# Loading two weight tiles of each layer's first feed-forward body ahead of the head slots

A Trainium2 kernel in raw Bass, reviewed for correctness before it was run.

## The reference

~~~python
import math
import jax, jax.numpy as jnp
from jax import lax
import numpy as np
D_MODEL = 2048
BATCH = 1
SEQ = 256
DEPTH = 2
HEAD_DIM = 64
EPS = 1e-6
NEG = -1e30
A_WIDTH = D_MODEL // 2
A_BLOCKS = 16
A_BLOCK = A_WIDTH // A_BLOCKS
CONV_WIDTH = 4
RG_C = 8.0
B_HEADS = (D_MODEL // 2) // HEAD_DIM
B_WIDTH = B_HEADS * HEAD_DIM
DILATION_PAIRS = ((128, 1), (512, 4), (2048, 16))
EVEN_IN = 2 * A_WIDTH + 3 * B_WIDTH
EVEN_MIX = A_WIDTH + B_WIDTH
C_HEADS = D_MODEL // (2 * HEAD_DIM)
C_QK = HEAD_DIM
C_V = 2 * HEAD_DIM
ODD_IN = C_HEADS * (4 * C_QK + C_V)
ODD_MIX = C_HEADS * C_V
Q_BLOCK = 128
ROPE_THETA = 500000.0
ROT_DIM = HEAD_DIM // 4
D_FF = -(-8 * D_MODEL // (3 * 256)) * 256
N_EVEN = (DEPTH + 1) // 2
N_ODD = DEPTH // 2
kernel_name = "hybrid_rglru_dilated_diffattn_encoder"
def rms_norm(x, g):
    xf = x.astype(jnp.float32)
    y = xf * lax.rsqrt(jnp.mean(xf * xf, axis=-1, keepdims=True) + EPS)
    return (y * g.astype(jnp.float32)).astype(x.dtype)
def rope_tables(seq):
    pos = jnp.arange(seq, dtype=jnp.float32)
    inv = ROPE_THETA ** (-jnp.arange(0, ROT_DIM, 2, dtype=jnp.float32) / ROT_DIM)
    ang = pos[:, None] * inv[None, :]
    return jnp.cos(ang), jnp.sin(ang)
def apply_partial_rope(x, cos, sin):
    half = ROT_DIM // 2
    shp = (1, x.shape[1]) + (1,) * (x.ndim - 3) + (half,)
    c = cos.reshape(shp)
    s = sin.reshape(shp)
    x1 = x[..., :half].astype(jnp.float32)
    x2 = x[..., half:ROT_DIM].astype(jnp.float32)
    return jnp.concatenate([x1 * c - x2 * s, x2 * c + x1 * s,
                            x[..., ROT_DIM:].astype(jnp.float32)], axis=-1)
def _lin_combine(left, right):
    a_l, b_l = left
    a_r, b_r = right
    return a_l * a_r, a_r * b_l + b_r
def linear_scan(a, u, reverse):
    _, h = lax.associative_scan(_lin_combine, (a, u), reverse=reverse, axis=1)
    return h
def bidirectional_rglru(xc, w_r, b_r, w_i, b_i, lam):
    bsz, seq, _ = xc.shape
    xf = xc.astype(jnp.float32)
    xb = xf.reshape(bsz, seq, A_BLOCKS, A_BLOCK)
    r = jax.nn.sigmoid(jnp.einsum('bsne,dnef->dbsnf', xb, w_r.astype(jnp.float32)).reshape(2, bsz, seq, A_WIDTH)
                       + b_r.astype(jnp.float32)[:, None, None, :])
    i = jax.nn.sigmoid(jnp.einsum('bsne,dnef->dbsnf', xb, w_i.astype(jnp.float32)).reshape(2, bsz, seq, A_WIDTH)
                       + b_i.astype(jnp.float32)[:, None, None, :])
    log_a = -RG_C * r * jax.nn.softplus(-lam.astype(jnp.float32))[:, None, None, :]
    a = jnp.exp(log_a)
    u = jnp.sqrt(jnp.maximum(-jnp.expm1(2.0 * log_a), 0.0)) * (i * xf[None])
    h_fwd = linear_scan(a[0], u[0], reverse=False)
    h_bwd = linear_scan(a[1], u[1], reverse=True)
    return h_fwd + h_bwd
def dilated_branch(q, k, v, window, dilation):
    bsz, seq, nh, dh = q.shape
    half = window // (2 * dilation)
    blk = half
    L = seq // dilation
    nb = -(-L // blk)
    pad = nb * blk - L
    def by_residue(t):
        return t.reshape(bsz, L, dilation, nh, dh).transpose(0, 2, 1, 3, 4)
    def neighbours(t):
        tp = jnp.pad(t, ((0, 0), (0, 0), (blk, pad + blk), (0, 0), (0, 0)))
        tp = tp.reshape(bsz, dilation, nb + 2, blk, nh, dh)
        return jnp.concatenate([tp[:, :, :-2], tp[:, :, 1:-1], tp[:, :, 2:]], axis=3)
    qb = jnp.pad(by_residue(q), ((0, 0), (0, 0), (0, pad), (0, 0), (0, 0)))
    qb = qb.reshape(bsz, dilation, nb, blk, nh, dh)
    kb = neighbours(by_residue(k))
    vb = neighbours(by_residue(v))
    s = jnp.einsum('bdnqhe,bdnkhe->bdnhqk', qb, kb)
    rel = jnp.arange(3 * blk)[None, :] - blk - jnp.arange(blk)[:, None]
    band = jnp.abs(rel) <= half
    key_u = jnp.arange(nb)[:, None] * blk - blk + jnp.arange(3 * blk)[None, :]
    inrange = (key_u >= 0) & (key_u < L)
    valid = band[None, :, :] & inrange[:, None, :]
    s = jnp.where(valid[None, None, :, None, :, :], s, NEG)
    m = jnp.max(s, axis=-1, keepdims=True)
    p = jnp.exp(s - m)
    den = jnp.sum(p, axis=-1, keepdims=True)
    o = jnp.einsum('bdnhqk,bdnkhe->bdnqhe', p, vb) / den.transpose(0, 1, 2, 4, 3, 5)
    lse = (m + jnp.log(den))[..., 0].transpose(0, 1, 2, 4, 3)
    def back(t):
        t = t.reshape((bsz, dilation, nb * blk) + t.shape[4:])[:, :, :L]
        t = jnp.swapaxes(t, 1, 2)
        return t.reshape((bsz, seq) + t.shape[3:])
    return back(o), back(lse)
def dilated_mixture_attention(q, k, v):
    outs, lses = [], []
    for window, dilation in DILATION_PAIRS:
        o, l = dilated_branch(q, k, v, window, dilation)
        outs.append(o)
        lses.append(l)
    wts = jax.nn.softmax(jnp.stack(lses, axis=0), axis=0)
    return jnp.sum(wts[..., None] * jnp.stack(outs, axis=0), axis=0)
def even_mixer(h, w_in, conv_w, conv_b, w_r, b_r, w_i, b_i, lam, w_out, cos, sin):
    bsz, seq, _ = h.shape
    z = h @ w_in
    o1, o2, o3, o4 = A_WIDTH, 2 * A_WIDTH, 2 * A_WIDTH + B_WIDTH, 2 * A_WIDTH + 2 * B_WIDTH
    gate, xr, q, k, v = z[..., :o1], z[..., o1:o2], z[..., o2:o3], z[..., o3:o4], z[..., o4:]
    xc = lax.conv_general_dilated(
        xr, conv_w[:, None, :], window_strides=(1,),
        padding=[(CONV_WIDTH // 2, CONV_WIDTH - 1 - CONV_WIDTH // 2)],
        dimension_numbers=('NWC', 'WIO', 'NWC'), feature_group_count=A_WIDTH) + conv_b
    y_a = bidirectional_rglru(xc, w_r, b_r, w_i, b_i, lam) * jax.nn.gelu(gate.astype(jnp.float32))
    q = apply_partial_rope(q.reshape(bsz, seq, B_HEADS, HEAD_DIM), cos, sin) * (HEAD_DIM ** -0.5)
    k = apply_partial_rope(k.reshape(bsz, seq, B_HEADS, HEAD_DIM), cos, sin)
    v = v.reshape(bsz, seq, B_HEADS, HEAD_DIM).astype(jnp.float32)
    y_b = dilated_mixture_attention(q, k, v).reshape(bsz, seq, B_WIDTH)
    y = jnp.concatenate([y_a, y_b], axis=-1).astype(w_out.dtype)
    return y @ w_out
def diff_attention_mixer(h, w_in, lq1, lk1, lq2, lk2, subln, w_out, lam_init, cos, sin):
    bsz, seq, _ = h.shape
    z = h @ w_in
    qk_w = C_HEADS * 2 * C_QK
    q = z[..., :qk_w].reshape(bsz, seq, C_HEADS, 2, C_QK)
    k = z[..., qk_w:2 * qk_w].reshape(bsz, seq, C_HEADS, 2, C_QK)
    v = z[..., 2 * qk_w:].reshape(bsz, seq, C_HEADS, C_V).astype(jnp.float32)
    q = apply_partial_rope(q, cos, sin) * (C_QK ** -0.5)
    k = apply_partial_rope(k, cos, sin)
    f32 = jnp.float32
    lam = (jnp.exp(jnp.sum(lq1.astype(f32) * lk1.astype(f32)))
           - jnp.exp(jnp.sum(lq2.astype(f32) * lk2.astype(f32))) + lam_init)
    nq = seq // Q_BLOCK
    qb = jnp.swapaxes(q.reshape(bsz, nq, Q_BLOCK, C_HEADS, 2, C_QK), 0, 1)
    def block(qblk):
        s = jnp.einsum('bqhje,bkhje->bhjqk', qblk, k)
        p = jax.nn.softmax(s, axis=-1)
        att = p[:, :, 0] - lam * p[:, :, 1]
        return jnp.einsum('bhqk,bkhe->bqhe', att, v)
    o = jnp.swapaxes(lax.map(block, qb), 0, 1).reshape(bsz, seq, C_HEADS, C_V)
    o = rms_norm(o, subln) * (1.0 - lam_init)
    return o.reshape(bsz, seq, ODD_MIX).astype(w_out.dtype) @ w_out
def swiglu(h, w_gate, w_up, w_down):
    return (jax.nn.silu(h @ w_gate) * (h @ w_up)) @ w_down
def setup_inputs(seed: int = 0) -> dict:
    key = jax.random.key(seed)
    ks = iter(jax.random.split(key, 40))
    def nrm(shape, scale):
        return jax.random.normal(next(ks), shape, jnp.float32) * scale
    def gain(shape):
        return 1.0 + nrm(shape, 0.02)
    x = nrm((BATCH, SEQ, D_MODEL), 1.0)
    norm_mix_pre = gain((DEPTH, D_MODEL))
    norm_mix_post = gain((DEPTH, D_MODEL))
    norm_ffn_pre = gain((DEPTH, D_MODEL))
    norm_ffn_post = gain((DEPTH, D_MODEL))
    ev_w_in = nrm((N_EVEN, D_MODEL, EVEN_IN), D_MODEL ** -0.5)
    ev_conv_w = nrm((N_EVEN, CONV_WIDTH, A_WIDTH), CONV_WIDTH ** -0.5)
    ev_conv_b = nrm((N_EVEN, A_WIDTH), 0.02)
    ev_w_r = nrm((N_EVEN, 2, A_BLOCKS, A_BLOCK, A_BLOCK), A_BLOCK ** -0.5)
    ev_b_r = nrm((N_EVEN, 2, A_WIDTH), 0.02)
    ev_w_i = nrm((N_EVEN, 2, A_BLOCKS, A_BLOCK, A_BLOCK), A_BLOCK ** -0.5)
    ev_b_i = nrm((N_EVEN, 2, A_WIDTH), 0.02)
    a_c = jax.random.uniform(next(ks), (N_EVEN, 2, A_WIDTH), jnp.float32, 0.9, 0.999)
    base = a_c ** (1.0 / RG_C)
    ev_lam = jnp.log(base) - jnp.log1p(-base)
    ev_w_out = nrm((N_EVEN, EVEN_MIX, D_MODEL), EVEN_MIX ** -0.5)
    od_w_in = nrm((N_ODD, D_MODEL, ODD_IN), D_MODEL ** -0.5)
    od_lam_q1 = nrm((N_ODD, C_QK), 0.1)
    od_lam_k1 = nrm((N_ODD, C_QK), 0.1)
    od_lam_q2 = nrm((N_ODD, C_QK), 0.1)
    od_lam_k2 = nrm((N_ODD, C_QK), 0.1)
    od_subln = gain((N_ODD, C_V))
    od_w_out = nrm((N_ODD, ODD_MIX, D_MODEL), ODD_MIX ** -0.5)
    ffn_w_gate = nrm((DEPTH, D_MODEL, D_FF), D_MODEL ** -0.5)
    ffn_w_up = nrm((DEPTH, D_MODEL, D_FF), D_MODEL ** -0.5)
    ffn_w_down = nrm((DEPTH, D_FF, D_MODEL), D_FF ** -0.5)
    return {"x": x, "norm_mix_pre": norm_mix_pre, "norm_mix_post": norm_mix_post,
            "norm_ffn_pre": norm_ffn_pre, "norm_ffn_post": norm_ffn_post,
            "ev_w_in": ev_w_in, "ev_conv_w": ev_conv_w, "ev_conv_b": ev_conv_b,
            "ev_w_r": ev_w_r, "ev_b_r": ev_b_r, "ev_w_i": ev_w_i, "ev_b_i": ev_b_i,
            "ev_lam": ev_lam, "ev_w_out": ev_w_out,
            "od_w_in": od_w_in, "od_lam_q1": od_lam_q1, "od_lam_k1": od_lam_k1,
            "od_lam_q2": od_lam_q2, "od_lam_k2": od_lam_k2, "od_subln": od_subln,
            "od_w_out": od_w_out,
            "ffn_w_gate": ffn_w_gate, "ffn_w_up": ffn_w_up, "ffn_w_down": ffn_w_down}
def reference(x, norm_mix_pre, norm_mix_post, norm_ffn_pre, norm_ffn_post,
              ev_w_in, ev_conv_w, ev_conv_b, ev_w_r, ev_b_r, ev_w_i, ev_b_i, ev_lam, ev_w_out,
              od_w_in, od_lam_q1, od_lam_k1, od_lam_q2, od_lam_k2, od_subln, od_w_out,
              ffn_w_gate, ffn_w_up, ffn_w_down):
    seq = x.shape[1]
    cos, sin = rope_tables(seq)
    for layer in range(DEPTH):
        h = rms_norm(x, norm_mix_pre[layer])
        j = layer // 2
        if layer % 2 == 0:
            m = even_mixer(h, ev_w_in[j], ev_conv_w[j], ev_conv_b[j], ev_w_r[j], ev_b_r[j],
                           ev_w_i[j], ev_b_i[j], ev_lam[j], ev_w_out[j], cos, sin)
        else:
            lam_init = 0.8 - 0.6 * math.exp(-0.3 * layer)
            m = diff_attention_mixer(h, od_w_in[j], od_lam_q1[j], od_lam_k1[j], od_lam_q2[j],
                                     od_lam_k2[j], od_subln[j], od_w_out[j], lam_init, cos, sin)
        x = x + rms_norm(m.astype(x.dtype), norm_mix_post[layer])
        h = rms_norm(x, norm_ffn_pre[layer])
        f = swiglu(h, ffn_w_gate[layer], ffn_w_up[layer], ffn_w_down[layer])
        x = x + rms_norm(f.astype(x.dtype), norm_ffn_post[layer])
    return x
_drawn_inputs = setup_inputs
def setup_inputs(seed=0):
    import zlib
    import numpy as np
    out = dict(_drawn_inputs(seed))
    spreads = {}
    factors = {'norm_ffn_post': 3.466,
     'ev_b_r': 8.0,
     'ev_b_i': 8.0,
     'od_lam_k2': 3.777,
     'od_subln': 40.896,
     'od_lam_k1': 3.431}
    for name, (base, spread) in spreads.items():
        noise = np.random.default_rng([zlib.crc32(name.encode()), seed]).standard_normal(out[name].shape)
        drawn = base * np.exp(spread * noise) if base else spread * noise
        out[name] = __import__('jax').numpy.asarray(drawn.astype(out[name].dtype))
    for name, factor in factors.items():
        out[name] = (out[name] * factor).astype(out[name].dtype)
    return out
~~~

## The kernel before

This version passed the check below.

Parts that the change does not touch are left out, as marked.

~~~python
import math
from contextlib import ExitStack
import numpy as np
import concourse.bass as bass
from concourse import mybir
F32 = mybir.dt.float32
F32R = mybir.dt.float32r
BF16 = mybir.dt.bfloat16
ALU = mybir.AluOpType
ACT = mybir.ActivationFunctionType
AX = mybir.AxisListType
P = 128
T = 256
NT = T // P
D = 2048
KC = 512
KT = KC // P
NC = D // KC
EPS = 1e-6
NEG = -1e30
HD = 64
SCALE = HD ** -0.5
ROT = HD // 4
AW = D // 2
AT = AW // P
CONV = 4
DFF = -(-8 * D // (3 * 256)) * 256
NF = DFF // KC
CV = 2 * HD
LAM_INIT = 0.8 - 0.6 * math.exp(-0.3)
SCRATCH = 1024
RAW, HI, LO = 3, 4, 3
BLOCK_RAW = 5
HI_LEAD, LO_LEAD = 3, 2
PAR_SLOT = 6
RG_FIRST = 8
WARM_UP = 5
TILE_UNITS = 3
RG_X = 6
KEYS_SLOT = ((20, 31), (4,))
XP = T + CONV - 1
PAR = 3 * 2 * AT + (CONV + 1) * AT
C_LAM, C_BR, C_BI, C_CW, C_CB = 0, 2 * AT, 4 * AT, 6 * AT, 6 * AT + CONV * AT
HEADS_OF_GROUP = 8
SERIES = 9
class Task:
    def __init__(self, kind, b=0, layer=None, slot=None, passes=(0, 3), src=None, what=None, g=0, t=0, c=0, i=0,
                 n=0, u=0, s=0, head=0, head_free=0, v_group=0, evac=None):
        self.kind, self.b, self.layer = kind, b, layer
        self.slot, self.passes = slot, passes
        self.src, self.what = src, what
        self.g, self.t, self.c, self.i = g, t, c, i
        self.n, self.u, self.s = n, u, s
        self.head, self.head_free, self.v_group, self.evac = head, head_free, v_group, evac
        self.rope = 0
        self.hi = self.e = self.m = self.stat = self.sq = self.update = self.gained = None
        self.prev_pt = self.tok_free = self.stage_free = None
class Slot:
    def __init__(self, u, kg, n, first, last, w, cb=0, region="h", layer=0):
        self.u, self.n, self.first, self.last, self.layer = u, n, first, last, layer
        self.w, self.kg, self.cb, self.lhs = w, kg, cb, (region, kg)
        self.recurrent = w == "ev_out" and kg < 2
        self.adds, self.starts = w in ("ev_out", "od_out", "down"), w != "down" and kg == 0
        self.pre, self.early, self.mid, self.post = [], [], [], []
        self.b = self.block_e = self.block_m = None
ENTRIES = ("P1", "P5", "P3", "P6", "g2", "P2", "P7", "P4", "u3", "g3", "u2", "d0", "d1", "d2", "d3")
LOADS = ("u1", "u0", "g0", "g2", "g1", "u3", "g3", "u2", "d0", "d1", "d3", "d2")
FORMS = ("P5", "P6", "P7", "P4")
SUMS = ("S2", "S3")
PLAIN = {"P1": "g0", "P2": "g1", "P3": "u1"}
class Body:
    def __init__(self, layer, j, index, u, n, e, m, n_head):
        self.layer, self.j, self.index, self.first = layer, j, index, j == 0
        self.base, self.e, self.m = u, e, m
        self.u = {name: u + i for i, name in enumerate(ENTRIES)}
        if self.first:
            self.u["P1"] = u - 1
        self.up, self.gate, self.down = n, n + 1, n + 2
        self.head_up, self.next = n_head + 1, None
        self.form = {name: len(FORMS) * index + i + 1 for i, name in enumerate(FORMS)}
        self.sum = {name: len(SUMS) * index + i + 1 for i, name in enumerate(SUMS)}
class Part:
    def __init__(self, layer=0, tasks=None, bodies=None, tail=None):
        self.layer, self.tasks, self.bodies, self.tail = layer, tasks, bodies, tail
class Tail:
    def __init__(self, e, m):
        self.e, self.m = e, m
def ahead(u, lead):
    return u + 1 + min(lead, 1 + max(u, 0) // 2)
class Plan:
    def __init__(self):
        self.u = self.n = self.e = self.m = self.heads = self.ropes = 0
        self.stats = self.squares = self.updates = self.xm = 0
        self.y_gains, self.y_counts = {"pool": 0, "dve": 0}, {}
        self.source = {}
        self.ready, self.read, self.pt, self.parts = {}, {}, {}, []
        self.stat, self.update, self.squared, self.y_gained = {}, {}, {}, {}
        self.bodies = 0
        self.place, self.formed, self.heads_of = {}, {}, []
    def slot(self, w, kg, n, first, last, **where):
        self.u += 1
        return Slot(self.u - 1, kg, n, first, last, w, **where)
def mixer_slots(plan, layer):
    slots, evacs, b = [], {}, 2 * layer
    def unit(w, kg, cb, region, first, last):
        slots.append(plan.slot(w, kg, plan.n, first, last, cb=cb, region=region, layer=layer))
        plan.n += last
    if layer == 0:
        order = ([("xr", g, 2 + g) for g in range(2)] + [("gate", g, g) for g in range(2)]
                 + [(w, g, 4 + 2 * i + g) for g in range(2) for i, w in enumerate("qkv")])
        groups, w_in, w_out = 2, "ev_in", "ev_out"
    else:
        order = [(w, g, 4 * i + g) for g in range(4) for i, w in enumerate("qkv")]
        groups, w_in, w_out = 4, "od_in", "od_out"
    def put(slot, front=False, **what):
        task = Task(layer=layer, b=b, **what)
        slots[slot].post.insert(0, task) if front else slots[slot].post.append(task)
        return task
    if layer == 0:
# ... lines 120 to 122 left out
        plan.n += 2
    for i, (what, g, cb) in enumerate(order):
        if layer == 0 and i < 2:
            s = len(slots) - 2 + i
# ... lines 127 to 191 left out
def half(slot, t, after_high=(), after_low=()):
    if not after_high and not after_low:
        return [Task("half", slot=slot, t=t)]
    high, low, rest = (Task("half", slot=slot, t=t, passes=(j, j + 1)) for j in range(3))
    return [high, *after_high, low, *after_low, rest]
def hi(u):
    return Task("hi", u=u)
def lo(u):
    return Task("lo", u=u)
def add_output(slot, t):
    return [Task("add_output", slot=slot, t=t)] if slot.adds else []
def run(slots):
    tasks = []
    for s in slots:
        tasks += s.pre + half(s, 0) + s.early
        tasks += [hi(u) for u in range(max(TILE_UNITS, ahead(s.u - 1, HI_LEAD)), ahead(s.u, HI_LEAD))]
        tasks += [lo(u) for u in range(max(TILE_UNITS, ahead(s.u - 1, LO_LEAD)), ahead(s.u, LO_LEAD))]
        tasks += add_output(s, 0) + s.mid + half(s, 1) + add_output(s, 1) + s.post
    return tasks
def head_end(slots, body):
    def left(name):
        return Task("sums", 2 * body.layer + 1, body.layer, what=name)
    def ahead_of(slot, before, lead):
        return range(ahead(before, lead), min(ahead(slot.u, lead), body.u["P5"]))
    tasks, before = [], slots[0].u - 1
    for i, s in enumerate(slots):
        if i == len(slots) - 1:
            tasks.append(Task("first_product", src=body))
        tasks += half(s, 0)
        tasks += [hi(u) for u in ahead_of(s, before, HI_LEAD)] + [lo(u) for u in ahead_of(s, before, LO_LEAD)]
        before = s.u
        if i == len(slots) - 2:
            tasks += [left("S1"), left("S3"), left("S2"), left("S4")]
        if i == len(slots) - 1:
            tasks += [Task("form", src=body, what="P5"), hi(body.u["P5"]), lo(body.u["P5"])]
        tasks += half(s, 1) + s.post
    return tasks
def boundary_tasks(b):
    return (lambda c, t: Task("update", b, c=c, t=t), lambda c, t: Task("T", b, src="x", g=c, t=t),
            lambda c, t: Task("square", b, c=c, t=t))
def first_boundary(slots):
    square = boundary_tasks(0)[2]
    for c, s in ((2, 3), (3, 4)):
        slots[s].early += [Task("input_T", c=c), Task("input_lo", c=c)]
    slots[3].early.append(Task("load_parameters"))
    slots[4].early += [square(c, t) for c in range(2) for t in range(NT)]
    slots[5].early += [Task("input", c=c) for c in range(NC)]
    slots[5].early.append(Task("rms_x", 0))
    tile_units = [Task("tile_unit", slot=slot, u=slot.u) for slot in slots[:TILE_UNITS]]
    tasks = [task for task in run(slots) if not (task.kind == "half" and task.slot.u < TILE_UNITS)]
    def place(kind, u):
        return next(i for i, task in enumerate(tasks) if task.kind == kind and task.u == u)
# ... lines 244 to 248 left out
def y_tasks(b):
    return (lambda slot, t: Task("add_output", slot=slot, t=t), lambda slot, t: Task("y_square", b, slot=slot, t=t),
            lambda t: Task("rms_y", b, t=t), lambda c, t, engine="pool": Task("y_gain", b, c=c, t=t, what=engine))
def boundary(b, before, after):
    update, turn, square = boundary_tasks(b)
# ... lines 254 to 256 left out
    u = s0.u
    tasks = [hi(u + 3)] + half(s0, 0) + [lo(u + 2)] + half(s1, 0) + half(s0, 1, [add(s1, 0), add(s0, 0)])
    tasks += [hi(u + 4), y_square(s1, 0)] + half(s2, 0, [lo(u + 3)]) + [add(s2, 0), y_square(s0, 0), add(s0, 1)]
    tasks += half(s1, 1) + half(s3, 0)
    tasks += [add(s1, 1), lo(u + 4), y_square(s2, 0), y_gain(1, 0), y_square(s0, 1), add(s3, 0), y_square(s1, 1), y_gain(0, 0), y_gain(1, 1, "dve"), y_gain(0, 1, "dve")]
    tasks += half(s2, 1, [y_square(s3, 0)]) + [rms_y(0), add(s2, 1), update(0, 0), hi(u + 5), y_square(s2, 1)]
    tasks += half(s3, 1)
# ... lines 264 to 347 left out
def make_plan():
    plan, before = Plan(), None
    for layer in range(2):
# ... lines 351 to 382 left out
        for t in range(NT):
            plan.read["tok", t] = plan.e - NT + t
        before = [plan.slot("down", 0, plan.n - NC + cb, True, True, cb=cb, region="y", layer=layer) for cb in range(NC)]
        for slot in before:
            slot.block_e, slot.block_m = plan.e - NT, plan.m - NT
    tasks = last_boundary(4, before)
    number(plan, tasks)
    plan.parts.append(Part(tasks=tasks))
    place_loads(plan)
    return plan
class Place:
    def __init__(self, buf, count, free):
        self.buf, self.count, self.free = buf, count, free
def place_loads(plan):
    count, free, age = [0] * BLOCK_RAW, [()] * BLOCK_RAW, list(range(BLOCK_RAW))
    order = 0
    def take(key, buffers, released):
        nonlocal order
        buf = min(buffers, key=lambda i: age[i])
        count[buf] += 1
        plan.place[key] = Place(buf, count[buf], free[buf])
        free[buf] = released
        order += 1
        age[buf] = BLOCK_RAW + order
    age[3:] = [-2, -1]
    for part in plan.parts:
        for task in part.tasks or ():
            if task.kind == "tile_unit" or task.kind == "half" and task.t == 0 and task.passes[0] == 0:
                take(task.slot.u, range(RAW), (("lo", task.slot.u + 1),))
        for body in part.bodies or ():
            lo_of = {name: ("lo", u + 1) for name, u in body.u.items()}
            form_of = {name: ("form", n) for name, n in body.form.items()}
            released = {"g0": (lo_of["P4"],), "u0": (lo_of["P7"],), "u1": (lo_of["P3"], form_of["P7"]),
                        "g1": (lo_of["P2"], form_of["P4"])}
            for name in LOADS:
                take((body.index, name), range(BLOCK_RAW), released.get(name) or (lo_of[name],))
            for name in FORMS:
                plan.formed[body.u[name]] = body.form[name]
            for name in ENTRIES:
                weight = {"P4": "g0", "P5": "g0", "P6": "g0", "P7": "u0"}.get(name) or PLAIN.get(name, name)
                plan.place[body.u[name]] = plan.place[body.index, weight]
def trunk(nc, x, norm_mix_pre, norm_mix_post, norm_ffn_pre, norm_ffn_post,
          ev_w_in, ev_conv_w, ev_conv_b, ev_w_r, ev_b_r, ev_w_i, ev_b_i, ev_lam, ev_w_out,
          od_w_in, od_lam_q1, od_lam_k1, od_lam_q2, od_lam_k2, od_subln, od_w_out,
          ffn_w_gate, ffn_w_up, ffn_w_down, log_count, rope, identity, pre_T, x_T, out):
    plan = make_plan()
    weights = {"ev_in": [ev_w_in[0]], "ev_out": [ev_w_out[0]], "od_in": [None, od_w_in[0]],
               "od_out": [None, od_w_out[0]], "gate": ffn_w_gate, "up": ffn_w_up, "down": ffn_w_down}
    x_rows = x[0].rearrange("(t p) d -> p t d", p=P)
    out_rows = out[0].rearrange("(t p) d -> p t d", p=P)
    with ExitStack() as ctx:
        def sb(name, shape, dt=F32):
            return ctx.enter_context(nc.sbuf_tensor(name, shape, dt))
        def sem(name):
            return ctx.enter_context(nc.semaphore(name))
        raw = [sb(f"raw{i}", [P, KT, KC]) for i in range(RAW)]
        w_hi = [sb(f"w_hi{i}", [P, KT, KC], F32R) for i in range(HI)]
        w_lo = [sb(f"w_lo{i}", [P, KT, KC], F32R) for i in range(LO)]
        xs = sb("xs", [P, NT, D])
        yacc = sb("yacc", [P, NT, D])
# ... lines 443 to 445 left out
        y_lo = sb("y_lo", [P, 2 * KT, T], F32R)
        tok = sb("tok", [P, NT, KC])
        stage = sb("stage", [P, NT, KC])
        gx = sb("gx", [P, max(AT * XP, D)])
        gq = sb("gq", [P, D])
# ... lines 451 to 458 left out
        sub_gain = sb("sub_gain", [P, CV])
        junk = sb("junk", [P, KC], BF16)
        par = sb("par", [P, PAR])
        rot = sb("rot", [P, 2, KC // HD, ROT])
# ... lines 463 to 468 left out
        with ExitStack() as attention:
            vb = [attention.enter_context(nc.sbuf_tensor(f"vb{i}", [P, NT, KC], F32)) for i in range(2)]
# ... lines 471 to 503 left out
        acc = [[ctx.enter_context(nc.psum_tensor(f"acc{i}{t}", [P, KC], F32)) for t in range(NT)] for i in range(2)]
        tp = [ctx.enter_context(nc.psum_tensor(f"tp{i}", [P, KT, P], F32)) for i in range(2)]
        sc = ctx.enter_context(nc.psum_tensor("sc", [P, 2, T], F32))
        pv = ctx.enter_context(nc.psum_tensor("pv", [P, 2, T], F32))
# ... lines 508 to 582 left out
        LEFT = ("S1", "S3", "S2", "S4")
        spare_of = {"S1": spare[0], "S3": spare[3], "S2": spare[2], "S4": spare[1]}
        RG_ACT, RG_DECAY, RG_SCAN, RG_OUT = 8, 2, 5, 2
        PREP = 25
# ... lines 587 to 599 left out
        def wait_last(eng, body, column, t):
            name = last_of(column, t)
            eng.wait_ge(unit_done if t or name[0] == "P" else half_done, body.u[name] + 1)
        def operand(lhs, hi, k, t):
            region, kg = lhs
# ... lines 605 to 619 left out
        def _(sp):
            def load_tiles(u, src):
                for k in range(KT):
                    sp.dma_start(raw[u][:, k, :], src[k * P:(k + 1) * P, :]).then_inc(first_landed[u][k] if k < KT - 1 else landed[u], 16)
            def load(key, src):
                place = plan.place[key]
                for what, value in place.free:
                    sp.wait_ge(lo_done if what == "lo" else form_done, value)
                sp.dma_start(raw[place.buf][:, :, :], src.rearrange("(k p) n -> p k n", p=P)).then_inc(landed[place.buf], 16)
            def input_chunk(c):
                cols = slice(c * KC, (c + 1) * KC)
                sp.dma_start(xs[:, :, cols], x_rows[:, :, cols]).then_inc(x_in[c], 16)
            def input_T(c):
                tiles = slice(c * KT, (c + 1) * KT)
                sp.dma_start(xT[:, tiles, :], x_T.rearrange("(k p) t -> p k t", p=P)[:, tiles, :]).then_inc(xT_in[c], 16)
            def load_parameters():
                for row, src in ((C_LAM, ev_lam[0].rearrange("d (i p) -> (d i) p", p=P)),
                                 (C_BR, ev_b_r[0].rearrange("d (i p) -> (d i) p", p=P)),
                                 (C_BI, ev_b_i[0].rearrange("d (i p) -> (d i) p", p=P)),
                                 (C_CW, ev_conv_w[0].rearrange("j (i p) -> (j i) p", p=P)),
                                 (C_CB, ev_conv_b[0].rearrange("(i p) -> i p", p=P))):
                    sp.dma_start(packed[row:row + src.shape[0], :], src).then_inc(par_in, 16)
                for i, src in enumerate((od_lam_q1, od_lam_k1, od_lam_q2, od_lam_k2)):
                    sp.dma_start(lqk[:, HD * i:HD * (i + 1)], src[0].partition_broadcast(P)).then_inc(par_in, 16)
                sp.dma_start(sub_gain[:, :], od_subln[0].partition_broadcast(P)).then_inc(par_in, 16)
                sp.dma_start(logc[:, :, :], log_count.rearrange("(t p) k -> p t k", p=P)).then_inc(par_in, 16)
                sp.dma_start(ropes[:, :, :], rope.rearrange("(t p) k -> p t k", p=P)).then_inc(par_in, 16)
            def recurrence_weights(i):
                for j, w in enumerate((ev_w_r, ev_w_i)):
                    for half in range(2):
                        p0 = HD * half
                        sp.dma_start(rg_w[i % 2][p0:p0 + HD, 2 * j:2 * j + 2, p0:p0 + HD],
                                      w[0, :, 2 * i + half].rearrange("d e f -> e d f")).then_inc(rgw_in[i % 2], 16)
            def gains(b):
                if b == 1:
                    sp.wait_ge(rg_out, RG_OUT * AT)
                else:
                    sp.wait_ge(yg_pool, plan.y_counts[b - 1]["pool"])
                    sp.wait_ge(yg_dve, plan.y_counts[b - 1]["dve"])
                post = norm_mix_post[b // 2] if b % 2 else norm_ffn_post[b // 2 - 1]
                sp.dma_start(post_gain, post.partition_broadcast(P)).then_inc(gain_in, 16)
            def load_slot(slot):
                block = NF - 1 if slot.w == "down" else slot.kg
                rows = slice(block * KC, (block + 1) * KC)
                src = weights[slot.w][slot.layer][rows, slot.cb * KC:(slot.cb + 1) * KC]
                if slot.u < TILE_UNITS:
                    load_tiles(slot.u, src)
                else:
                    load(slot.u, src)
            def task_of(task):
                if task.kind == "tile_unit" or task.kind == "half" and task.t == 0 and task.passes[0] == 0:
                    load_slot(task.slot)
                elif task.kind == "gains":
                    gains(task.b)
                elif task.kind == "input":
                    input_chunk(task.c)
                    if task.c == 0:
                        sp.dma_start(ident[:, :], identity).then_inc(ident_in, 16)
                elif task.kind == "input_T":
                    input_T(task.c)
                elif task.kind == "load_parameters":
                    load_parameters()
                elif task.kind == "gate_weights":
                    if task.i < 2:
                        sp.wait_ge(zero_done, 3)
                        sp.wait_ge(unit_done, 1)
                    else:
                        sp.wait_ge(gates_done, task.i - 1)
                    recurrence_weights(task.i)
                elif task.kind == "store":
                    cols = slice(task.c * KC, (task.c + task.n) * KC)
                    sp.wait_ge(upd_done, plan.update[4, task.c + task.n - 1, task.t] + 1)
                    sp.dma_start(out_rows[:, task.t, cols], xs[:, task.t, cols]).then_inc(stored, 16)
            for part in plan.parts:
                if part.tasks:
                    for task in part.tasks:
                        task_of(task)
                    continue
                wg, wu, wd = (weights[w][part.layer] for w in ("gate", "up", "down"))
                def block_load(body, name):
                    cols, rows = slice((body.j + 1) * KC, (body.j + 2) * KC), slice(body.j * KC, (body.j + 1) * KC)
                    k = int(name[1])
                    if name[0] == "d":
                        src = wd[rows, k * KC:(k + 1) * KC]
                    else:
                        src = (wg if name[0] == "g" else wu)[k * KC:(k + 1) * KC, cols]
                    load((body.index, name), src)
                sp.wait_ge(s_done, plan.heads_of[part.layer])
                for body in part.bodies:
                    for name in LOADS:
                        block_load(body, name)
            sp.wait_ge(stored, 16 * 5)
        @block.scalar
        def _(act):
            def tile_hi(kt):
                act.activation(h_hi[:, kt, :], xT[:, kt, :], ACT.Copy, scale=pre[:, 0, kt:kt + 1]).then_inc(xT_hi, 1)
            def tile_unit(u):
                for k in range(KT):
                    act.wait_ge(first_landed[u][k] if k < KT - 1 else landed[u], 16)
                    act.activation(w_hi[u][:, k, :], raw[u][:, k, :], ACT.Copy).then_inc(hi_done if k == KT - 1 else first_hi, 1)
                    if u == 0 and k:
                        act.wait_ge(x0_in[k], 16)
                        tile_hi(k)
                    elif u == 2:
                        act.wait_ge(xT_in[1], 16)
                        tile_hi(KT + k)
            def chunk_hi(c):
                act.wait_ge(xT_in[c], 16)
                for kt in range(c * KT, (c + 1) * KT):
                    tile_hi(kt)
            def hi(u, formed=0):
                place = plan.place[u]
                if formed:
                    act.wait_ge(form_done, formed)
# ... lines 734 to 738 left out
            def square(task):
# ... lines 740 to 747 left out
                else:
                    act.wait_ge(upd_done, task.update + 1)
                    act.wait_ge(var_done, task.stat + 1)
                    c, src, sums = task.c, xs, ss_x
                act.activation(junk[:, :], src[:, task.t, c * KC:(c + 1) * KC], ACT.Square,
                               accum_out=sums[:, task.t, c:c + 1]).then_inc(sq_done, 1)
            def operand_hi(task):
# ... lines 755 to 825 left out
            def prob_transposed(task):
# ... lines 827 to 832 left out
                cols = 2 * T if task.layer == 0 else T
                act.activation(flat_pt[:, 0:cols], flat_tp[:, 0:cols], ACT.Copy).then_inc(tp_free[task.e % 2], 1)
            def values(task):
                if task.layer == 1:
# ... lines 837 to 917 left out
            def left_high(name, layer):
                act.wait_ge(left_sum, LEFT.index(name) + 1 + len(LEFT) * layer)
                act.activation(left_hi[name], spare_of[name].rearrange("p (k c) -> p k c", k=KT), ACT.Copy).then_inc(left_hi_done, 1)
            def stage_wait(body, t):
                if body.first:
                    wait_acc(act, body.head_up, t)
                else:
                    act.wait_ge(tok_ready[t], body.index)
            def block(body):
                def high(name):
# ... lines 928 to 936 left out
                def copy_fifth():
# ... lines 938 to 940 left out
                    else:
                        act.wait_ge(tok_ready[1], body.index)
                    act.activation(spare[3], product5, ACT.Copy).then_inc(copied[1], 1)
                def silu_low():
                    wait_acc(act, body.gate, 0)
                    stage_wait(body, 0)
                    act.activation(stage[:, 0, :], spare[0], ACT.Silu, scale=rstd_x[:, 0:1]).then_inc(silu_done[0], 1)
                def silu_high():
                    wait_acc(act, body.gate, 1)
                    stage_wait(body, 1)
                    act.activation(stage[:, 1, :], spare[2], ACT.Silu, scale=rstd_x[:, 1:2]).then_inc(silu_done[1], 1)
# ... lines 952 to 986 left out
        def _(pe):
            def warm_up():
                pe.wait_ge(zero_done, 2)
                for _ in range(WARM_UP):
                    pe.matmul(acc[1][1][:, 0:T], gq[:, 0:P], gq[:, 0:T], start=True, stop=True)
            def tile_unit(slot):
                u, n = slot.u, slot.n
                for k in range(KT):
                    for j, (a, w) in enumerate(((1, w_hi[u]), (1, w_lo[u]), (0, w_hi[u]))):
# ... lines 996 to 1004 left out
                        for t in range(NT):
                            mm = pe.matmul(acc[n][t][:, :], operand(slot.lhs, a, k, t), w[:, k, :],
                                           start=slot.first and k == 0 and j == 0, stop=False)
                            if k == KT - 1 and j == 2:
                                mm.then_inc(unit_done if t else half_done, 1)
            def product(u, n, lhs, first, last, t, passes=(0, 3), high=None, low=None):
                hi_tile, lo_tile = w_hi[u % HI], w_lo[u % LO]
                for j in range(*passes):
# ... lines 1013 to 1028 left out
            def single(u, bank, a_hi, a_lo, start, stop):
# ... lines 1030 to 1038 left out
                mm.then_inc(unit_done, 1)
            def rows(kg, t):
                return [b[:, kg * KT:(kg + 1) * KT, t * P:(t + 1) * P] for b in (h_hi, h_lo)]
            def first_product(body):
# ... lines 1043 to 1051 left out
            def task_of(task):
# ... lines 1053 to 1107 left out
                elif task.kind == "s0":
# ... lines 1109 to 1124 left out
                    else:
                        t = task.i % 2
                        mm = pe.matmul(sc[:, :, :].rearrange("p m t -> p (m t)"), q[:, kt, t * P:(t + 1) * P],
                                       k[:, kt, :, :].rearrange("p m t -> p (m t)"), start=True, stop=True)
                    mm.then_inc(s_done, 1)
                elif task.kind == "pt":
                    if task.layer == 0:
# ... lines 1132 to 1159 left out
            for part in plan.parts:
# ... lines 1161 to 1180 left out
                def formed(body, name, bank, rows_of, start, stop):
                    left = {"P5": "S1", "P6": "S2", "P7": "S3", "P3": "S4"}.get(name)
                    if left:
                        if body.first:
                            pe.wait_ge(left_lo_done, len(LEFT) * body.layer + LEFT.index(left) + 1)
                        rows_of = (left_hi[left], left_lo[left])
                    single(body.u[name], bank, *rows_of, start, stop)
                def down(body, j):
                    for t in range(NT):
                        product(body.u[f"d{j}"], body.down + j, ("y", 0), True, True, t,
                                high=None if j else (t_hi, body.m + t + 1), low=None if j else (tp_free[t], body.e // 2 + 1))
                def block(body):
# ... lines 1193 to 1200 left out
                    for name in ENTRIES:
                        if name == "P1":
                            if not body.first:
                                pe.wait_ge(copied[0], body.index)
                                first_product(body)
                        elif name == "P5":
                            if not body.first:
                                pe.wait_ge(copied[1], body.index)
                            formed(body, name, product5, None, True, True)
                            if body.first:
                                turn()
                        elif name == "P6":
                            pe.wait_ge(acc_free[1][1], body.gate // 2)
                            formed(body, name, acc[1][1][:, :], None, True, True)
                        elif name == "P7":
                            pe.wait_ge(acc_free[0][1], body.up // 2)
                            formed(body, name, acc[0][1][:, :], None, True, True)
                        elif name == "P2":
# ... lines 1219 to 1232 left out
        def _(dve):
            def tile_lo(kt):
                dve.wait_ge(*((xT_hi, kt) if kt else (x0_hi, 1)))
                dve.scalar_tensor_tensor(h_lo[:, kt, :], xT[:, kt, :], pre[:, 0, kt:kt + 1], h_hi[:, kt, :].bitcast(F32),
                                         ALU.mult, ALU.subtract).then_inc(xT_lo, 1)
            def tile_unit(u):
                if u == 0:
                    dve.wait_ge(pre_in, 16)
# ... lines 1241 to 1248 left out
            def chunk_lo(c):
                for kt in range(c * KT, (c + 1) * KT):
                    tile_lo(kt)
            def lo(u):
                dve.wait_ge(hi_done, u + 1)
                if u >= LO:
                    dve.wait_ge(unit_done, u - LO + 1)
                dve.tensor_tensor(w_lo[u % LO][:, :, :], raw[plan.place[u].buf][:, :, :],
                                  w_hi[u % HI][:, :, :].bitcast(F32), ALU.subtract).then_inc(lo_done, 1)
            def form(body, name):
                def weight(which):
                    place = plan.place[body.index, which]
# ... lines 1261 to 1263 left out
                if name == "P5":
                    up = weight("u0")
                    dve.tensor_tensor(g0, up, g0, ALU.subtract).then_inc(form_done, 1)
                elif name == "P6":
                    dve.tensor_tensor(g0, weight("u1"), g0, ALU.subtract).then_inc(form_done, 1)
                elif name == "P7":
                    up = weight("u0")
                    dve.tensor_tensor(up, weight("u1"), up, ALU.subtract).then_inc(form_done, 1)
                else:
                    dve.tensor_tensor(g0, weight("g1"), g0, ALU.subtract).then_inc(form_done, 1)
            def operand_lo(e, m, hi_ap, lo_ap):
                dve.wait_ge(t_hi, m + 1)
                dve.tensor_tensor(lo_ap, tp[e % 2][:, :, :], hi_ap.bitcast(F32), ALU.subtract).then_inc(tp_free[e % 2], 1)
            def left_low(name, layer):
                dve.wait_ge(left_hi_done, LEFT.index(name) + 1 + len(LEFT) * layer)
                dve.tensor_tensor(left_lo[name], spare_of[name].rearrange("p (k c) -> p k c", k=KT), left_hi[name].bitcast(F32),
                                  ALU.subtract).then_inc(left_lo_done, 1)
# ... lines 1281 to 1308 left out
            def y_gain(task):
# ... lines 1310 to 1312 left out
                y = yacc[:, task.t, cols]
                dve.tensor_tensor(y, y, post_gain[:, cols], ALU.mult).then_inc(yg_dve, 1)
            def add_output(n, u, cb, start, t):
                wait_product(dve, u, t)
# ... lines 1317 to 1321 left out
            def softmax(task):
                n = task.n
                dve.wait_ge(s_done, n + 1)
                if n:
                    dve.wait_ge(exp_done, n)
# ... lines 1327 to 1498 left out
            def block(body):
# ... lines 1500 to 1506 left out
                def second():
                    dve.wait_ge(unit_done, body.u["P6"] + 1)
                    dve.wait_ge(copied[0], body.index + 1)
                    if not body.first:
                        dve.wait_ge(spread, 2 * body.index)
                    dve.tensor_tensor(spare[1], acc[1][1][:, :], spare[0], ALU.add).then_inc(sum_done, 1)
                def third():
                    dve.wait_ge(unit_done, body.u["P7"] + 1)
                    dve.wait_ge(sum_done, body.sum["S2"])
                    dve.tensor_tensor(spare[2], acc[0][1][:, :], spare[1], ALU.add).then_inc(sum_done, 1)
                def corner(column, t, other, out):
                    n = body.gate if column == "g" else body.up
                    wait_last(dve, body, column, t)
                    if (column, t) != ("g", 0):
                        dve.wait_ge(spread, 2 * body.index + (1 if (column, t) == ("u", 0) else 2))
                    dve.tensor_tensor(out, acc[n % 2][t][:, :], other, ALU.add).then_inc(acc_free[n % 2][t], 1)
                def gated(t):
                    wait_acc(dve, body.up, t)
                    dve.wait_ge(silu_done[t], body.index + 1)
                    dve.wait_ge(tp_done, body.e + t + 1)
                    dve.scalar_tensor_tensor(tok[:, t, :], spare[3 if t else 1], rstd_x[:, t:t + 1], stage[:, t, :],
# ... lines 1528 to 1572 left out
        def _(pool):
# ... lines 1574 to 1580 left out
            def y_gain(task):
# ... lines 1582 to 1584 left out
                y = yacc[:, task.t, cols]
                pool.tensor_tensor(y, y, post_gain[:, cols], ALU.mult).then_inc(yg_pool, 1)
            def rotate(task):
                for t in range(NT):
# ... lines 1589 to 1630 left out
            def zero_keys(task):
                if task.layer == 1:
                    pool.wait_ge(s_done, HEADS_OF_GROUP)
                elif task.i == 0:
                    pool.wait_ge(conv_done, AT)
# ... lines 1636 to 1658 left out
            def left_sums(b, layer):
                done = len(LEFT) * layer
                def whole(dst, kg, t):
# ... lines 1662 to 1665 left out
                    pool.tensor_tensor(dst.rearrange("p (k c) -> p k c", k=KT), hi_ap.bitcast(F32), lo_ap.bitcast(F32),
                                       ALU.add).then_inc(left_part, 1)
                pool.wait_ge(pv_done, plan.heads_of[layer])
                whole(spare[1], 0, 1)
                whole(spare[0], 1, 1)
# ... lines 1671 to 1681 left out
            def spreads(body):
                pool.wait_ge(copied[1], body.index + 1)
                pool.wait_ge(sum_done, body.sum["S3"])
                pool.tensor_tensor(spare[1], spare[1], spare[3], ALU.add).then_inc(spread, 1)
                pool.wait_ge(spread, 2 * body.index + 1)
                pool.tensor_tensor(spare[3], spare[2], spare[3], ALU.add).then_inc(spread, 1)
            for section in plan.parts:
# ... lines 1689 to 1702 left out
_INS = ["x", "norm_mix_pre", "norm_mix_post", "norm_ffn_pre", "norm_ffn_post", "ev_w_in", "ev_conv_w", "ev_conv_b",
        "ev_w_r", "ev_b_r", "ev_w_i", "ev_b_i", "ev_lam", "ev_w_out", "od_w_in", "od_lam_q1", "od_lam_k1",
        "od_lam_q2", "od_lam_k2", "od_subln", "od_w_out", "ffn_w_gate", "ffn_w_up", "ffn_w_down"]
def kernel(**inputs):
# ... lines 1707 to 1716 left out
    args = [nc.dram_tensor(f"in_{n}", a.shape, mybir.dt.from_np(a.dtype), kind="ExternalInput").ap()
            for n, a in arrays.items()]
    args.append(nc.dram_tensor("out_0", arrays["x"].shape, F32, kind="ExternalOutput").ap())
# ... lines 1720 to 1723 left out
~~~

## The change

The first block body of each feed-forward layer needs `g0` and `u0` while the head slots still run, for `first_product` and for the formed operand `P5`. The change has the SP queue issue those two loads at the start of `head_end`, behind the same `s_done` wait that guards the extra raw buffers. `place_loads` assigns their buffers at that point, and `loads_of` drops the two names from the first body's later load list. The aim is to have both tiles resident before the last head slot needs them.

~~~diff
--- before.py
+++ after.py
@@ -64,8 +64,9 @@
         self.pre, self.early, self.mid, self.post = [], [], [], []
         self.b = self.block_e = self.block_m = None
 ENTRIES = ("P1", "P5", "P3", "P6", "g2", "P2", "P7", "P4", "u3", "g3", "u2", "d0", "d1", "d2", "d3")
 LOADS = ("u1", "u0", "g0", "g2", "g1", "u3", "g3", "u2", "d0", "d1", "d3", "d2")
+EARLY = ("g0", "u0")
 FORMS = ("P5", "P6", "P7", "P4")
 SUMS = ("S2", "S3")
 PLAIN = {"P1": "g0", "P2": "g1", "P3": "u1"}
 class Body:
@@ -78,8 +79,10 @@
         self.up, self.gate, self.down = n, n + 1, n + 2
         self.head_up, self.next = n_head + 1, None
         self.form = {name: len(FORMS) * index + i + 1 for i, name in enumerate(FORMS)}
         self.sum = {name: len(SUMS) * index + i + 1 for i, name in enumerate(SUMS)}
+def loads_of(body):
+    return tuple(name for name in LOADS if not (body.first and name in EARLY))
 class Part:
     def __init__(self, layer=0, tasks=None, bodies=None, tail=None):
         self.layer, self.tasks, self.bodies, self.tail = layer, tasks, bodies, tail
 class Tail:
@@ -214,8 +217,10 @@
     def ahead_of(slot, before, lead):
         return range(ahead(before, lead), min(ahead(slot.u, lead), body.u["P5"]))
     tasks, before = [], slots[0].u - 1
     for i, s in enumerate(slots):
+        if i == 0:
+            tasks += [Task("early_load", src=body, what=name) for name in EARLY]
         if i == len(slots) - 1:
             tasks.append(Task("first_product", src=body))
         tasks += half(s, 0)
         tasks += [hi(u) for u in ahead_of(s, before, HI_LEAD)] + [lo(u) for u in ahead_of(s, before, LO_LEAD)]
@@ -403,20 +408,23 @@
         plan.place[key] = Place(buf, count[buf], free[buf])
         free[buf] = released
         order += 1
         age[buf] = BLOCK_RAW + order
+    def released(body, name):
+        lo_of = {entry: ("lo", u + 1) for entry, u in body.u.items()}
+        form_of = {entry: ("form", n) for entry, n in body.form.items()}
+        return {"g0": (lo_of["P4"],), "u0": (lo_of["P7"],), "u1": (lo_of["P3"], form_of["P7"]),
+                "g1": (lo_of["P2"], form_of["P4"])}.get(name) or (lo_of[name],)
     age[3:] = [-2, -1]
     for part in plan.parts:
         for task in part.tasks or ():
-            if task.kind == "tile_unit" or task.kind == "half" and task.t == 0 and task.passes[0] == 0:
+            if task.kind == "early_load":
+                take((task.src.index, task.what), range(BLOCK_RAW), released(task.src, task.what))
+            elif task.kind == "tile_unit" or task.kind == "half" and task.t == 0 and task.passes[0] == 0:
                 take(task.slot.u, range(RAW), (("lo", task.slot.u + 1),))
         for body in part.bodies or ():
-            lo_of = {name: ("lo", u + 1) for name, u in body.u.items()}
-            form_of = {name: ("form", n) for name, n in body.form.items()}
-            released = {"g0": (lo_of["P4"],), "u0": (lo_of["P7"],), "u1": (lo_of["P3"], form_of["P7"]),
-                        "g1": (lo_of["P2"], form_of["P4"])}
-            for name in LOADS:
-                take((body.index, name), range(BLOCK_RAW), released.get(name) or (lo_of[name],))
+            for name in loads_of(body):
+                take((body.index, name), range(BLOCK_RAW), released(body, name))
             for name in FORMS:
                 plan.formed[body.u[name]] = body.form[name]
             for name in ENTRIES:
                 weight = {"P4": "g0", "P5": "g0", "P6": "g0", "P7": "u0"}.get(name) or PLAIN.get(name, name)
@@ -657,8 +665,16 @@
                     sp.wait_ge(yg_pool, plan.y_counts[b - 1]["pool"])
                     sp.wait_ge(yg_dve, plan.y_counts[b - 1]["dve"])
                 post = norm_mix_post[b // 2] if b % 2 else norm_ffn_post[b // 2 - 1]
                 sp.dma_start(post_gain, post.partition_broadcast(P)).then_inc(gain_in, 16)
+            def block_load(body, name):
+                cols, rows = slice((body.j + 1) * KC, (body.j + 2) * KC), slice(body.j * KC, (body.j + 1) * KC)
+                k = int(name[1])
+                if name[0] == "d":
+                    src = weights["down"][body.layer][rows, k * KC:(k + 1) * KC]
+                else:
+                    src = weights["gate" if name[0] == "g" else "up"][body.layer][k * KC:(k + 1) * KC, cols]
+                load((body.index, name), src)
             def load_slot(slot):
                 block = NF - 1 if slot.w == "down" else slot.kg
                 rows = slice(block * KC, (block + 1) * KC)
                 src = weights[slot.w][slot.layer][rows, slot.cb * KC:(slot.cb + 1) * KC]
@@ -668,8 +684,12 @@
                     load(slot.u, src)
             def task_of(task):
                 if task.kind == "tile_unit" or task.kind == "half" and task.t == 0 and task.passes[0] == 0:
                     load_slot(task.slot)
+                elif task.kind == "early_load":
+                    if task.what == EARLY[0]:
+                        sp.wait_ge(s_done, plan.heads_of[task.src.layer])
+                    block_load(task.src, task.what)
                 elif task.kind == "gains":
                     gains(task.b)
                 elif task.kind == "input":
                     input_chunk(task.c)
@@ -694,20 +714,10 @@
                 if part.tasks:
                     for task in part.tasks:
                         task_of(task)
                     continue
-                wg, wu, wd = (weights[w][part.layer] for w in ("gate", "up", "down"))
-                def block_load(body, name):
-                    cols, rows = slice((body.j + 1) * KC, (body.j + 2) * KC), slice(body.j * KC, (body.j + 1) * KC)
-                    k = int(name[1])
-                    if name[0] == "d":
-                        src = wd[rows, k * KC:(k + 1) * KC]
-                    else:
-                        src = (wg if name[0] == "g" else wu)[k * KC:(k + 1) * KC, cols]
-                    load((body.index, name), src)
-                sp.wait_ge(s_done, plan.heads_of[part.layer])
                 for body in part.bodies:
-                    for name in LOADS:
+                    for name in loads_of(body):
                         block_load(body, name)
             sp.wait_ge(stored, 16 * 5)
         @block.scalar
         def _(act):
~~~

## The check

The check is the build for the chip, then a run in the instruction-level simulator with its race detector on. The run must end, and the outputs must be finite and agree with the reference within bounds. The ways it can end:

A. it passes
B. a data race: two accesses to the same memory (SBUF, PSUM or DRAM) that nothing orders, a PSUM bank conflict among them
C. a semaphore race: a wait that different increments can meet, or an increment or clear that is not ordered with a wait and can change what the wait sees
D. deadlock or hang: instructions wait on each other for ever, whether the build finds the cycle, the simulator stops, or the run times out
E. NaN or inf turns up in an output or on the way
F. wrong values: finite, but they differ from the reference by more than the check allows
G. a read of memory that was never written or still holds another tile's data, or an access out of bounds
H. the build refuses the kernel: no space, an operand or instruction that the hardware rules do not allow, or a check of the builder such as low-precision accumulation
I. the chip stops the program with an error

## The review, before the run

**Buffer assignment of the raw tiles (least trust).** `take` picks `min(buffers, key=lambda i: age[i])`, and each take stamps a strictly rising age.

- In layer 0, `age[3:] = [-2, -1]`, so early `g0` gets raw 3 and early `u0` gets raw 4.
- `free[3]` becomes `(lo_of["P4"],)` and `free[4]` becomes `(lo_of["P7"],)`.
- The head slots that follow call `take(task.slot.u, range(RAW), ...)`. They stamp only raw 0 to 2, with ages newer than raw 3 and raw 4.

The body's remaining list is `u1, g2, g1, u3, ...`.

With three or more head slots, raw 0, 1 and 2 are all newer, so `u1` takes raw 3, which still holds `g0`. Its Place carries the wait `lo_done >= body.u["P4"] + 1`.

Take the body's base unit as u. ENTRIES gives P5 = u+1, P3 = u+2, P6 = u+3, g2 = u+4, P2 = u+5, P7 = u+6 and P4 = u+7. The waits are then:

- SP holds `u1` until `lo_done` reaches u+8.
- `PLAIN` makes P3 the unit of `u1`. ACT's `hi` for P3 needs the second landing in raw 3, and that DMA has not been issued.
- DVE's `lo` waits with `dve.wait_ge(hi_done, u + 1)` for that unit, so `lo_done` stops at u+2, well short of u+8.
- SP is in order, so nothing behind `u1` is loaded either. SP waits for DVE, DVE for ACT and ACT for SP.

A smaller head does not help. `head_end` indexes `len(slots) - 2`, so it has at least two slots. With two, one raw buffer is older than raw 3, and `u1` lands there. Then `g2` takes raw 3 and waits for P4's low part at u+7, while the `g2` unit is u+4. That is the same cycle. Only with no head slot after the early loads would `u1, g2, g1` fill raw 0 to 2, leaving `u3` and `g3` to reuse raw 3 and raw 4 safely.

**The old order, for comparison.** `u1` took raw 3, `u0` raw 4, and `g0, g2, g1` the three others. `u3` then waited on P3 and form P7, `g3` on P7, and `u2` on P4. Each wait named an entry earlier than the one it fed. Moving two takes in front of the head broke that property.

**The early DMAs themselves.** `sp.wait_ge(s_done, plan.heads_of[task.src.layer])` still precedes them. Every S matmul precedes the head, so this wait cannot block. It now runs before the last head-slot loads, which loses some incidental ordering through `lo_done`. The allocation of raw 3 and raw 4 is not shown, so a race with attention storage is possible. The explicit guard suggests that, of the attention storage, only the score operands share that memory.

**Semaphore counts.** Planned take order equals SP issue order for each buffer, including the early tasks, so the `landed` counts match. Each reuse waits before its DMA is issued. No wait can be met by a wrong increment.

**Layer 1.** Its mixer slots use only raw 0 to 2, so raw 3 and raw 4 are again the oldest at its head, and their old releases belong to layer 0. The same cycle would appear there, but layer 0 hangs first.

**Indices and names.** `block_load` uses `body.layer` and `body.j` with the same slices as before. `loads_of` removes exactly the two early names for `body.first`. `released` reads only dictionaries built in the Body constructor. All are safe.

**Other engines.** They should ignore the kind `early_load`, as they must ignore kinds such as `load_parameters`. Their dispatch is only partly visible, so a small risk remains.

**Numerics.** No arithmetic changes.

The Trainium skill's page on debugging hangs lists an unsatisfiable set of semaphore waits as a cause of kernel-level hangs, and this is one. It is fixed in the plan and does not depend on timing.

Chances: A 3%, B 3%, C 1%, D 90%, E 0%, F 1%, G 1%, H 1%, I 0%.

Forecast: D.

## The result

The version deadlocked.

~~~text
DeadlockException: Deadlock detected!
simulate(): machine quiescent with 30 timeline(s) still parked — deadlock:
  core 0 I-1679: parked on SemWait { wait: SyncWait { sync_type: semaphore, id: 103, ant_name: Some("landed3"), wait_mode: sem_ge_imm, wait_value: Some(32), wait_reg: None }, receive_overhead_ns: 4 }
  core 0 I-17744: parked on SemWait { wait: SyncWait { sync_type: semaphore, id: 103, ant_name: Some("landed3"), wait_mode: sem_ge_imm, wait_value: Some(32), wait_reg: None }, receive_overhead_ns: 7 }
  core 0 I-17746: parked on DeviceAcquire { device: Engine { engine: DVE, component: WAIT_STAGE }, role: OTHER, parts: DeviceParts { mask: 65535, mode: 0 } }
  core 0 I-21134: parked on SemWait { wait: SyncWait { sync_type: semaphore, id: 195, ant_name: Some("copied1"), wait_mode: sem_ge_imm, wait_value: Some(1), wait_reg: None }, receive_overhead_ns: 8 }
  core 0 I-257: parked on SemWait { wait: SyncWait { sync_type: semaphore, id: 127, ant_name: Some("lo_done"), wait_mode: sem_ge_imm, wait_value: Some(72), wait_reg: None }, receive_overhead_ns: 0 }
  core 0 I-6488: parked on DeviceAcquire { device: Engine { engine: PE, component: WAIT_STAGE }, role: OTHER, parts: DeviceParts { mask: 65535, mode: 0 } }
  core 0 I-6488: parked on SemWait { wait: SyncWait { sync_type: semaphore, id: 126, ant_name: Some("hi_done"), wait_mode: sem_ge_imm, wait_value: Some(67), wait_reg: None }, receive_overhead_ns: 29 }
  core 0 I-6489: parked on DeviceAcquire { device: Engine { engine: PE, component: WAIT_STAGE }, role: OTHER, parts: DeviceParts { mask: 65535, mode: 0 } }
  core 0 I-6490: parked on DeviceAcquire { device: Engine { engine: PE, component: WAIT_STAGE }, role: OTHER, parts: DeviceParts { mask: 65535, mode: 0 } }
  core 0 I-6491: parked on DeviceAcquire { device: Engine { engine: PE, component: WAIT_STAGE }, role: OTHER, parts: DeviceParts { mask: 65535, mode: 0 } }
  core 0 I-6493: parked on DeviceAcquire { device: Engine { engine: PE, component: WAIT_STAGE }, role: OTHER, parts: DeviceParts { mask: 65535, mode: 0 } }
  core 0 I-6494: parked on DeviceAcquire { device: Engine { engine: PE, component: WAIT_STAGE }, role: OTHER, parts: DeviceParts { mask: 65535, mode: 0 } }
  core 0 I-6495: parked on DeviceAcquire { device: Engine { engine: PE, component: WAIT_STAGE }, role: OTHER, parts: DeviceParts { mask: 65535, mode: 0 } }
  core 0 I-6496: parked on DeviceAcquire { device: Engine { engine: PE, component: WAIT_STAGE }, role: OTHER, parts: DeviceParts { mask: 65535, mode: 0 } }
  core 0 I-6
~~~

## The repair

A later version passed the same check. Against the failing version:

~~~diff
--- before.py
+++ after.py
@@ -60,18 +60,19 @@
         self.u, self.n, self.first, self.last, self.layer = u, n, first, last, layer
         self.w, self.kg, self.cb, self.lhs = w, kg, cb, (region, kg)
         self.recurrent = w == "ev_out" and kg < 2
         self.adds, self.starts = w in ("ev_out", "od_out", "down"), w != "down" and kg == 0
         self.pre, self.early, self.mid, self.post = [], [], [], []
         self.b = self.block_e = self.block_m = None
 ENTRIES = ("P1", "P5", "P3", "P6", "g2", "P2", "P7", "P4", "u3", "g3", "u2", "d0", "d1", "d2", "d3")
 LOADS = ("u1", "u0", "g0", "g2", "g1", "u3", "g3", "u2", "d0", "d1", "d3", "d2")
 EARLY = ("g0", "u0")
+EARLY_LEAD = 5.5
 FORMS = ("P5", "P6", "P7", "P4")
 SUMS = ("S2", "S3")
 PLAIN = {"P1": "g0", "P2": "g1", "P3": "u1"}
 class Body:
     def __init__(self, layer, j, index, u, n, e, m, n_head):
         self.layer, self.j, self.index, self.first = layer, j, index, j == 0
         self.base, self.e, self.m = u, e, m
         self.u = {name: u + i for i, name in enumerate(ENTRIES)}
         if self.first:
@@ -395,36 +396,36 @@
     plan.parts.append(Part(tasks=tasks))
     place_loads(plan)
     return plan
 class Place:
     def __init__(self, buf, count, free):
         self.buf, self.count, self.free = buf, count, free
 def place_loads(plan):
     count, free, age = [0] * BLOCK_RAW, [()] * BLOCK_RAW, list(range(BLOCK_RAW))
     order = 0
-    def take(key, buffers, released):
+    def take(key, buffers, released, later=0):
         nonlocal order
         buf = min(buffers, key=lambda i: age[i])
         count[buf] += 1
         plan.place[key] = Place(buf, count[buf], free[buf])
         free[buf] = released
         order += 1
-        age[buf] = BLOCK_RAW + order
+        age[buf] = BLOCK_RAW + order + later
     def released(body, name):
         lo_of = {entry: ("lo", u + 1) for entry, u in body.u.items()}
         form_of = {entry: ("form", n) for entry, n in body.form.items()}
         return {"g0": (lo_of["P4"],), "u0": (lo_of["P7"],), "u1": (lo_of["P3"], form_of["P7"]),
                 "g1": (lo_of["P2"], form_of["P4"])}.get(name) or (lo_of[name],)
     age[3:] = [-2, -1]
     for part in plan.parts:
         for task in part.tasks or ():
             if task.kind == "early_load":
-                take((task.src.index, task.what), range(BLOCK_RAW), released(task.src, task.what))
+                take((task.src.index, task.what), range(RAW, BLOCK_RAW), released(task.src, task.what), EARLY_LEAD)
             elif task.kind == "tile_unit" or task.kind == "half" and task.t == 0 and task.passes[0] == 0:
                 take(task.slot.u, range(RAW), (("lo", task.slot.u + 1),))
         for body in part.bodies or ():
             for name in loads_of(body):
                 take((body.index, name), range(BLOCK_RAW), released(body, name))
             for name in FORMS:
                 plan.formed[body.u[name]] = body.form[name]
             for name in ENTRIES:
                 weight = {"P4": "g0", "P5": "g0", "P6": "g0", "P7": "u0"}.get(name) or PLAIN.get(name, name)
~~~

## Which parts matter

Each of these was run through the same check:

- only the part of the repair at lines 69 to 69 (from `FORMS = ("P5", "P6", "P7", "P4")`) of the failing version: deadlocked, as before
- only the part of the repair at lines 404 to 404 (from `def take(key, buffers, released):`) of the failing version: deadlocked, as before
- the repair without its part at lines 411 to 411 (from `age[buf] = BLOCK_RAW + order`) of the failing version: deadlocked, as before
- the repair without its part at lines 421 to 421 (from `take((task.src.index, task.what), range(BLOCK_RAW), released(task.src,`) of the failing version: deadlocked, as before

## Why

The fault is the pair of lines that moves the two takes ahead of the head slots: the `early_load` tasks in `head_end`, and `take((task.src.index, task.what), range(BLOCK_RAW), released(task.src, task.what))` in `place_loads`. `take` gives out the buffer with the lowest age among those offered, which after the start is the one taken longest ago, whatever it still holds.

Let N takes precede the early ones. `g0` takes raw 3 with age N+6, and `u0` takes raw 4 with age N+7. The H head slots that follow may only take raw 0 to 2. With H at least 3, those three end with ages N+8 or more. The body's first remaining load, `u1`, therefore finds raw 3 oldest, although `g0` is needed there until P4. Its Place carries `("lo", body.u["P4"] + 1)`.

The message gives the numbers:

- I-257 waits for `lo_done` 72, so P4 is unit 71 and the body's base is 64. This is SP ahead of the `u1` DMA.
- `landed3` 32 is the second landing in raw 3, at 16 per load. The first was `g0`; the second is `u1`, not yet issued.
- PE waits for `hi_done` 67, which is unit 66, base + 2. That is P3, whose weight is `u1`.
- `copied1` at 1 fits `pool.wait_ge(copied[1], body.index + 1)` with index 0, so the stop is in layer 0's first body.

In code order, SP's wait for 72 stands before the `u1` DMA. On ACT, the high part of P3 is counted in `hi_done` before that of P4. On DVE, form P6, which reads `weight("u1")`, is numbered before form P4, and P4's low part needs form P4. So the 72nd `lo_done` lies behind the landing of `u1`, and the landing lies behind the 72nd `lo_done`. SP works in order, so no later load is issued either.

The repair adds `later` to the age and passes `EARLY_LEAD` for the two early takes, giving them ages N+11.5 and N+12.5. Had `g2`, not `u1`, been put in raw 3 (H = 2), PE would have stopped at `hi_done` 69. The printed 67 thus means H is at least 3. With H = 5, by the same arithmetic, `g1` would fall into raw 3 under the repair and hang, so its pass points to H of 3 or 4.

In both cases `u1`, `g2` and `g1` now take raw 0 to 2, released by head slots:

- With H = 3, `g3` takes raw 3 and waits for P4, which comes before it in ENTRIES.
- With H = 4, `u3` takes raw 3 after P4, and `u2` takes raw 4 after P7.

By this replay every wait in the first body then names a head slot or an earlier entry. This cures the cycle; no check is loosened.

The runs of parts agree. Without the age line (411), or without the changed call (421), the version deadlocks as before. The constant alone and the new parameter alone also deadlock, since neither changes an age; they only support the other two lines.

Line 421 also narrows the choice to `range(RAW, BLOCK_RAW)`. By the printed code raw 3 and raw 4 are the oldest at each head anyway, so this looks redundant. The run without line 411 kept the narrowing without an effective lead and deadlocked; the lead without the narrowing was not run. H itself sits in lines left out, as does the line that makes I-17744 wait. Layer 1 was never reached in the failing run.

## On a chip

Yes: the cycle is in the kernel's own semaphore waits and does not depend on timing, so a chip would hang on it until the execute times out. This rests on the code and on the Trainium skill's page on debugging hangs, which gives unsatisfiable semaphore waits as a cause; it was not run on a chip.

## The review in hindsight

The review was right, and the deciding step was to run `take` by hand: head slots stamp only raw 0 to 2, so "`u1` takes raw 3, which still holds `g0`", with a wait of base + 8 against a unit at base + 2. The tool printed these as `lo_done` 72 and, for unit 66, `hi_done` 67.

One detail differs. The review closed the cycle on DVE through `dve.wait_ge(hi_done, u + 1)` in `lo`. The message shows two streams parked on `landed3` 32. I-17744, numbered just before DVE's I-17746, is most likely DVE itself. The printed `lo` has no wait on a landing, so this is probably the form for P6, which reads `weight("u1")`. DVE would then hang directly on SP's load and not by way of ACT. The cycle and the letter are the same.

The review treated two head slots and three or more separately. By the arithmetic both hang, but the message fits only the second.

## What to carry to other kernels

When a load is moved earlier in a plan that picks buffers by age, replay the allocator from that point: a buffer taken early looks oldest first, even though its contents are needed late. For each reuse, compare the unit whose completion frees the buffer with the first unit or form that reads the new load, or a load queued behind it. If the freeing unit is not the earlier one and units run in order, an in-order load queue waits for work that waits for the load. An age offset that fixes this depends on how many takes lie between, so recount it when that number changes.
